# A change to a kernel

A Trainium2 kernel in raw Bass. Each change is traced through the code before it is run; then its result is given, and at the end why.

## The inputs

From the reference program:

~~~python
D_MODEL = 1024
BATCH = 1
SEQ = 1024
DEPTH = 1
GLA_HEADS = 4
GLA_DK = 64
GLA_DV = 128
GLA_RANK = 16
GLA_TAU = 16.0
GLA_CHUNK = 16
DIFF_HEADS = 4
DIFF_DH = 64
DIFF_DV = 2 * DIFF_DH
Q_BLOCK = 128
ALIBI_MAX_BIAS = 8.0
D_FF = 2816
EPS = 1e-6
N_BRANCH = 2
N_MOD = 9
GLA_KW = GLA_HEADS * GLA_DK
GLA_VW = GLA_HEADS * GLA_DV
DIFF_QW = DIFF_HEADS * 2 * DIFF_DH
DIFF_VW = DIFF_HEADS * DIFF_DV
IN_SIZES = (GLA_KW, GLA_KW, GLA_VW, GLA_VW, GLA_RANK, DIFF_QW, DIFF_QW, DIFF_VW, N_BRANCH * D_MODEL)
IN_COLS = GLA_KW * 2 + GLA_VW * 2 + GLA_RANK + DIFF_QW * 2 + DIFF_VW + N_BRANCH * D_MODEL
kernel_name = "hybrid_gla_diffattn_macaron_adaln"
_drawn_inputs = setup_inputs
def setup_inputs(seed: int = 0) -> dict:
    key = jax.random.key(seed)
    ks = jax.random.split(key, 24)
    L, D = DEPTH, D_MODEL
    nrm = jax.random.normal
    def gain(k, n):
        return 1.0 + 0.02 * nrm(k, (L, n), jnp.float32)
    return {
        "x": nrm(ks[0], (BATCH, SEQ, D), jnp.float32),
        "c": nrm(ks[1], (BATCH, D), jnp.float32),
        "w_ada": nrm(ks[2], (L, D, N_MOD * D), jnp.float32) * (0.5 * D ** -0.5),
        "b_ada": 0.02 * nrm(ks[3], (L, N_MOD * D), jnp.float32),
        "ffn1_norm": gain(ks[4], D),
        "ffn1_w_in": nrm(ks[5], (L, D, 2 * D_FF), jnp.float32) * D ** -0.5,
        "ffn1_w_out": nrm(ks[6], (L, D_FF, D), jnp.float32) * D_FF ** -0.5,
        "mix_norm": gain(ks[7], D),
        "w_in": nrm(ks[8], (L, D, IN_COLS), jnp.float32) * D ** -0.5,
        "gla_alpha_w2": nrm(ks[9], (L, GLA_RANK, GLA_KW), jnp.float32) * GLA_RANK ** -0.5,
        "gla_alpha_b": 0.1 * nrm(ks[10], (L, GLA_KW), jnp.float32),
        "gla_head_norm": gain(ks[11], GLA_DV),
        "diff_lq1": 0.1 * nrm(ks[12], (L, DIFF_DH), jnp.float32),
        "diff_lk1": 0.1 * nrm(ks[13], (L, DIFF_DH), jnp.float32),
        "diff_lq2": 0.1 * nrm(ks[14], (L, DIFF_DH), jnp.float32),
        "diff_lk2": 0.1 * nrm(ks[15], (L, DIFF_DH), jnp.float32),
        "diff_head_norm": gain(ks[16], DIFF_DV),
        "w_branch_a": nrm(ks[17], (L, GLA_VW, D), jnp.float32) * GLA_VW ** -0.5,
        "w_branch_b": nrm(ks[18], (L, DIFF_VW, D), jnp.float32) * DIFF_VW ** -0.5,
        "w_out": nrm(ks[19], (L, D, D), jnp.float32) * D ** -0.5,
        "ffn2_norm": gain(ks[20], D),
        "ffn2_w_in": nrm(ks[21], (L, D, 2 * D_FF), jnp.float32) * D ** -0.5,
        "ffn2_w_out": nrm(ks[22], (L, D_FF, D), jnp.float32) * D_FF ** -0.5,
        "final_norm": 1.0 + 0.02 * nrm(ks[23], (D,), jnp.float32),
    }
def setup_inputs(seed=0):
    import zlib
    import numpy as np
    out = dict(_drawn_inputs(seed))
    spreads = {}
    factors = {'b_ada': 2.951,
     'ffn1_norm': 8.0,
     'mix_norm': 8.0,
     'gla_alpha_b': 8.0,
     'gla_head_norm': 23.342,
     'diff_lq1': 7.387,
     'diff_lk1': 3.125,
     'diff_lq2': 64.0,
     'diff_lk2': 6.233,
     'diff_head_norm': 64.0,
     'ffn2_norm': 30.442,
     'final_norm': 8.42}
    for name, (base, spread) in spreads.items():
        noise = np.random.default_rng([zlib.crc32(name.encode()), seed]).standard_normal(out[name].shape)
        drawn = base * np.exp(spread * noise) if base else spread * noise
        out[name] = __import__('jax').numpy.asarray(drawn.astype(out[name].dtype))
    for name, factor in factors.items():
        out[name] = (out[name] * factor).astype(out[name].dtype)
    return out
~~~

## The kernel

This version passes the check below. Parts that the changes do not touch are left out, as marked.

~~~python
import numpy as np
import concourse.bass as bass
from concourse import mybir
from contextlib import ExitStack
F32 = mybir.dt.float32
F32R = mybir.dt.float32r
I32 = mybir.dt.int32
ALU = mybir.AluOpType
ACT = mybir.ActivationFunctionType
AX = mybir.AxisListType
P = 128
D = 1024
S = 1024
KT = D // P
TT = S // P
HALF = S // 2
# ... lines 17 to 39 left out
EC = (LEVELS + 2) * P
# ... lines 41 to 63 left out
def build_program(nc, a, out):
    ctx = ExitStack()
    with ctx:
        def sb(name, shape, dt=F32):
            return ctx.enter_context(nc.sbuf_tensor(name, shape, dt))
        def sem(name):
            return ctx.enter_context(nc.semaphore(name))
# ... lines 71 to 91 left out
        def at(st_, name, shape, dt=F32):
            return st_.enter_context(nc.sbuf_tensor(name, shape, dt))
# ... lines 94 to 102 left out
        with stage() as st_:
            at(st_, "pad_un", [P, (FRONT + 32 * 1024) // 4])
            unf = at(st_, "unf", [P, 4, 4, HALF])
            at(st_, "pad_t4", [P, (48 + 8) * 1024 // 4])
            t4_raw = at(st_, "t4_raw", [P, 4, HALF])
# ... lines 108 to 137 left out
        def un_place(n, hf, k):
            if n == 1:
                return un_b[piece(n, hf, k) % 4]
            return unf[:, hf + 2 * (k // 4), k % 4, :]
# ... lines 142 to 146 left out
        def u_place(n, hf, k):
            if n == 1:
                return u_hi[:, hf, k, :], u_lo[:, hf, k, :]
            hi, lo = block_of(hf, k // 4)
            return hi[:, k % 4, :], lo[:, k % 4, :]
        B00, B10, B11, T4 = block_of(0, 0), block_of(0, 1), block_of(1, 1), (t4[:, 0], t4[:, 1])
        T3, T2, T1 = (t32[:, 0], t32[:, 1]), (t32[:, 2], t32[:, 3]), (t1[:, 0], t1[:, 1])
# ... lines 154 to 184 left out
        mx = sm("mx", [P, 2, 2, 2])
        nmx = sm("nmx", [P, 2, 2])
        lsum = sm("lsum", [P, 2, 2])
        rec = sm("rec", [P, 2, 2])
        ratio = sm("ratio", [P, 2])
        y_hi = [rar[:, j * S:(j + 1) * S] for j in (0, 6, 1, 4)]
        y_lo = [rar[:, j * S:(j + 1) * S] for j in (2, 7, 3, 5)]
        z = [far[:, j * S:(j + 1) * S] for j in (6, 7, 5, 8, 0, 1, 2, 3)]
        sig_b = [far[:, 4 * S + j * HALF:4 * S + (j + 1) * HALF] for j in range(2)]
        h_dram = nc.dram_tensor("h_dram", (P, KT * S), F32).ap()
        ps = [ctx.enter_context(nc.psum_tensor(f"ps{i}", [P, HALF], F32)) for i in range(8)]
        def fm(name):
            return vecT[:, ROWS[name][0]:ROWS[name][1]]
        vec_in = sem("vec_in")
        const_ready = sem("const_ready")
        vec_t = sem("vec_t")
        vecT_ready = sem("vecT_ready")
        c_ready = sem("c_ready")
        x_in = [sem(f"x_in{j}") for j in range(TT)]
        x_t = sem("x_t")
        h_act = sem("h_act")
        ada_in = [sem(f"ada_in{j}") for j in range(KT)]
        ada_used = sem("ada_used")
        half_in = [sem(f"half_in{j}") for j in range(2)]
        half_used = sem("half_used")
        dsh_ready = sem("dsh_ready")
        gate_ready = sem("gate_ready")
        hs_high = sem("hs_high")
        hs_ready = sem("hs_ready")
        hs_used = sem("hs_used")
        combined = sem("combined")
        classic_done = sem("classic_done")
        p1_kept = sem("p1_kept")
        tile_step = sem("tile_step")
        t_dve = sem("t_dve")
        t_pool = sem("t_pool")
        thi_ready = sem("thi_ready")
        tlo_dve = sem("tlo_dve")
        tlo_pool = sem("tlo_pool")
        ada_sum = sem("ada_sum")
        mod_ready = sem("mod_ready")
        scale_ready = sem("scale_ready")
        w_in_sem = [sem(f"w_loaded{j}") for j in range(SLOTS)]
        w_go = sem("w_go")
        w_high = sem("w_high")
        w_split = sem("w_split")
        unit_done = sem("unit_done")
        sq_ready = sem("sq_ready")
        sq_used = sem("sq_used")
        ln_ready = sem("ln_ready")
        rstd_ready = sem("rstd_ready")
        un_ready = sem("un_ready")
        uhi_ready = sem("uhi_ready")
        un2_ready = sem("un2_ready")
        ulo_dve = sem("ulo_dve")
        ulo_pool = sem("ulo_pool")
        ms_done = sem("ms_done")
        out_half = sem("out_half")
        silu_ready = sem("silu_ready")
        prod_ready = sem("prod_ready")
        hhi_ready = sem("hhi_ready")
        hlo_ready = sem("hlo_ready")
        out_done = sem("out_done")
        acc_done = sem("acc_done")
        y_ready = sem("y_ready")
        low_init = sem("low_init")
        w2_in = sem("w2_in")
        lam_in = sem("lam_in")
        spill = sem("spill")
        low_ready = sem("low_ready")
        z_done = sem("z_done")
        abs_ready = sem("abs_ready")
        ez_ready = sem("ez_ready")
        lz_ready = sem("lz_ready")
# ... lines 259 to 388 left out
        def sq_count(n, hf, k):
            return n * 2 * KT + SQUARES[n].index((hf, k)) + 1
        def add_count(n, hf, k):
            return n * 2 * (KT - 1) + [t for t in SQUARES[n] if t[1] > 0].index((hf, k)) + 1
        def half_added(n, hf):
            return add_count(n, hf, KT - 1)
        def piece(n, hf, k):
            return (2 * n + hf) * KT + k
# ... lines 397 to 407 left out
            return x.rearrange("p (j two r) -> p j two r", two=2, r=P >> (l + 1))[:, :, 1, :]
        def blocks(x, l):
            return x.rearrange("p (j r) -> p j r", r=P >> (l + 1))
        POOL_LEVELS = 6
        def k_products(eng, t, c, levels):
            for l in levels:
                e = first_halves(ed[c][:, l * P:(l + 1) * P], l)
                mult = eng.tensor_tensor(e, e, first_halves(gk[c][:, tile(t)], l), ALU.mult)
            return mult
        def sum_cols(m):
            if isinstance(m, int) and m < 3:
                return (ps[7][:, 0:KT], ps[6][:, KT:2 * KT], ps[0][:, 0:KT])[m]
            return ps[7][:, 0:KT]
        def group_hs(f, g):
            return f * FFN_HS + 8 + 18 * (g - 1)
        def second_hs(f, g):
            return group_hs(f, g) + 11
        def down_hs(f, g):
            return group_hs(f, g + 1) + (0 if isinstance(g, int) and g == GROUPS - 1 else 7)
        def step(f, t, what):
            return STEPS * (f * (FT - CLASSIC) + t - CLASSIC) + what
        def hs_cols(n):
            return slice(n % 2 * HALF, (n % 2 + 1) * HALF)
        def raw_loads(f, r):
            return f * (FFN_LOADS + MIX_LOADS) + r // SLOTS + 1
        def mix_loads(u):
            return FFN_LOADS + u // SLOTS + 1
        def ffn_place(g, i, last):
            if last:
                return i // KT, i % KT
            return i // 4 % 2, 4 * (i // 8) + i % 4
        def outs_before(f, g):
            return f * (14 * (GROUPS - 1) + 15) + 14 * g
# ... lines 441 to 449 stand in the diff
            return {"T1": unf[:, 0, i], "T3": unf[:, 1, i], "T2": unf[:, 3, i], "T4": t4_raw[:, i]}[what]
        def t_place(what, i):
            hi, lo = {"T1": T1, "T2": T2, "T3": T3, "T4": T4}[what]
            return hi[:, i, :], lo[:, i, :]
        @block.sync
        def _(sp):
            def columns(u, w, c):
                if u < SLOTS:
                    sp.wait_ge(hs_ready, (188, 191, 192)[u])
                else:
                    sp.wait_ge(w_split, u - SLOTS + 1)
                sp.dma_start(w_raw[:, u % SLOTS, :].rearrange("p (k m) -> p k m", k=KT),
                             w[:, c].rearrange("(k p) m -> p k m", p=P)).then_inc(w_in_sem[u % SLOTS], 16)
            def ffn_columns(f, slot, c, freed):
                if freed is not None:
                    sp.wait_ge(hs_ready, freed)
                sp.dma_start(w_raw[:, slot, :].rearrange("p (k m) -> p k m", k=KT),
                             W_IN[f][:, c].rearrange("(k p) m -> p k m", p=P)).then_inc(w_in_sem[slot], 16)
            def gate_col(f, slot, t, freed):
                ffn_columns(f, slot, bass.ds(t * P, P), freed)
            def up_col(f, slot, t, freed):
                ffn_columns(f, slot, bass.ds(D_FF + t * P, P), freed)
            def out_rows(f, slot, t, freed):
                sp.wait_ge(hs_ready, freed)
                sp.dma_start(w_raw[:, slot, :], W_OUT[f][bass.ds(t * P, P), :]).then_inc(w_in_sem[slot], 16)
            def ada_whole(m, k):
                if m > 0:
                    sp.wait_ge(ada_used, KT * (m - 1) + k + 1)
                sp.dma_start(ada_full[:, k, :], a["w_ada"][0][k * P:(k + 1) * P, m * D:(m + 1) * D]
                             ).then_inc(ada_in[k], 16)
            def ada_piece(m, q):
                i = 2 * KT * (m - 3) + q
# ... lines 482 to 486 left out
            def ffn(f):
# ... lines 488 to 506 left out
                def body(g, m=None, more=True):
                    b = group_hs(f, g)
                    out_rows(f, 1, 2 * g - 1, b + 6)
                    gate_col(f, 2, 2 * g + 1, b + 7)
                    if m is not None:
                        ada_piece(m, 2)
                        ada_piece(m, 3)
                    up_col(f, 0, 2 * g + 1, b + 10)
                    if m is not None:
                        ada_piece(m, 4)
                    if more:
                        gate_col(f, 1, 2 * g + 2, b + 11)
                    else:
                        out_rows(f, 1, 2 * g, b + 11)
                    if m is not None:
                        for q in range(5, 12):
                            ada_piece(m, q)
                    if more:
                        up_col(f, 2, 2 * g + 2, b + 17)
                        out_rows(f, 0, 2 * g, b + 18)
                    else:
                        out_rows(f, 2, 2 * g + 1, b + 17)
                    if m is not None:
                        for q in range(12, 2 * KT):
                            ada_piece(m, q)
                        if not (isinstance(m, int) and m == N_MOD - 1):
                            ada_piece(m + 1, 0)
                            ada_piece(m + 1, 1)
                first = 1
                if f == 0:
                    first = N_MOD - 2
                    with sp.Fori(1, first - 1) as g:
                        body(g, g + 2)
                    body(first - 1, N_MOD - 1)
                with sp.Fori(first, GROUPS - 1) as g:
                    body(g)
                body(GROUPS - 1, more=False)
# ... lines 544 to 593 left out
        def _(pool):
# ... lines 595 to 628 left out
            def split_unit(u):
# ... lines 630 to 638 left out
                nc.gpsimd.tensor_tensor(w_lo[:, slot, :], w_raw[:, slot, :], w_hi[:, slot, :].bitcast(F32),
                                        ALU.subtract).then_inc(w_split, 1)
# ... lines 641 to 643 left out
            def classic_unit(f, c):
# ... lines 645 to 653 left out
                nc.gpsimd.tensor_tensor(w_lo[:, slot, :], w_raw[:, slot, :], w_hi[:, slot, :].bitcast(F32),
                                        ALU.subtract).then_inc(hs_ready, 2)
            def split_hs(n, ring, src):
                pool.wait_ge(hs_used, n - HS_SLOTS + 1)
                pool.sem_inc(w_go, 1)
                hi, lo = w_hi[:, ring // 2, hs_cols(ring)], w_lo[:, ring // 2, hs_cols(ring)]
                nc.gpsimd.tensor_scalar(hi, src, 1.0, 0.0, ALU.mult, ALU.add).then_inc(hs_high, 1)
                pool.wait_ge(hs_high, n + 1)
                nc.gpsimd.tensor_tensor(lo, src, hi.bitcast(F32), ALU.subtract).then_inc(hs_ready, 1)
            def adds(n, first=0, last=2 * KT):
                for hf, k in SQUARES[n][first:last]:
                    if k == 0:
                        continue
                    pool.wait_ge(sq_ready, sq_count(n, hf, k))
                    c = add_count(n, hf, k)
                    if k >= 2:
                        pool.wait_ge(sq_used, add_count(n, hf, k - 1))
                    nc.gpsimd.tensor_tensor(rstd[n][hf], rstd[n][hf], sq_b[n][c % 2], ALU.add).then_inc(sq_used, 1)
            def lows(n, hf, ks):
                for k in ks:
                    j = piece(n, hf, k)
                    hi, lo = u_place(n, hf, k)
                    pool.wait_ge(un2_ready, j // 2 + 1)
                    nc.gpsimd.tensor_tensor(lo, un_place(n, hf, k), hi.bitcast(F32), ALU.subtract).then_inc(ulo_pool, 1)
            def norm(n):
                if n == 0:
                    adds(n)
                    classic_unit(0, 0)
                    classic_unit(0, 1)
                    lows(n, 0, (1, 3, 5, 7))
                elif n == 1:
                    straight(0, 1)
                    adds(n)
                    lows(n, 0, (1, 3))
                    straight(1, 1)
                    lows(n, 0, (5, 7))
                else:
                    adds(n, 0, 14)
                    classic_unit(1, 0)
                    lows(n, 0, (1, 3))
                    adds(n, 14, 15)
                    lows(n, 0, (5,))
                    adds(n, 15)
                    lows(n, 0, (7,))
                    classic_unit(1, 1)
                lows(n, 1, (1, 3, 5, 7))
                if n == 1:
# ... lines 701 to 724 stand in the diff
                u0, u1 = [w_raw[:, up, j * HALF:(j + 1) * HALF] for j in range(2)]
                c = 4 * (f * (FT - CLASSIC) + t - CLASSIC)
                pool.wait_ge(w_in_sem[gate], 16 * loads[0])
                pool.wait_ge(w_in_sem[up], 16 * loads[1])
                split_hs(n, ring % HS_SLOTS, u0)
                nc.gpsimd.tensor_tensor(s1_raw[:], g0, g1, ALU.add).then_inc(combined, 1)
                nc.gpsimd.tensor_tensor(g0, u0, g0, ALU.subtract).then_inc(combined, 1)
                pool.wait_ge(combined, c + 2)
                nc.gpsimd.tensor_tensor(u0, s1_raw[:], u0, ALU.subtract).then_inc(combined, 1)
                pool.wait_ge(combined, c + 3)
                split_hs(n + 1, (ring + 1) % HS_SLOTS, u0)
                if midway is not None:
                    midway()
                split_hs(n + 2, (ring + 2) % HS_SLOTS, g0)
                split_hs(n + 3, (ring + 3) % HS_SLOTS, s1_raw[:])
                split_hs(n + 4, (ring + 4) % HS_SLOTS, u1)
                split_hs(n + 5, (ring + 5) % HS_SLOTS, g1)
                nc.gpsimd.tensor_tensor(u1, u1, u0, ALU.subtract).then_inc(combined, 1)
                pool.wait_ge(combined, c + 4)
                split_hs(n + 6, (ring + 6) % HS_SLOTS, u1)
            def out_tiles(n, ring, raw, loads):
                for j in range(2):
                    pool.wait_ge(w_in_sem[raw[j]], 16 * loads[j])
                for i in range(4):
# ... lines 749 to 767 stand in the diff
                out_tiles((f + 1) * FFN_HS - 4, 2, (1, 2), (l0, l0))
            norm(0)
            ffn(0)
            pool.wait_ge(mod_ready, N_MOD)
            nc.gpsimd.memset(low, 1.0).then_inc(low_init, 1)
            norm(1)
            straight(3, U_HEAD + SLOTS - 3)
            for t in range(TT):
                if t == 0:
                    pool.wait_ge(gqk_act, 4)
                    pool.wait_ge(gqk_dve, 4)
                for c in range(CT):
                    pool.wait_ge(piece_used, piece_at["E", t, c, 2] + 1)
                    k_products(pool, t, c, range(POOL_LEVELS)).then_inc(mult_pool, 1)
            pool.wait_ge(o_done, TT)
            nc.gpsimd.iota(bias_b, [[-1, S]], base=S - P, channel_multiplier=1,
                           allow_small_or_imprecise_dtypes=True).then_inc(bias_ready, 1)
            pool.wait_ge(bias_ready, 1)
            nc.gpsimd.tensor_scalar(bias_b, bias_b, -DIFF_DH ** 0.5 * 2.0 ** (-ALIBI / DIFF_H), 0.0, ALU.mult,
                                    ALU.add).then_inc(bias_ready, 1)
            pool.wait_ge(bias_ready, 2)
            nc.gpsimd.affine_select(out=bias_b, in_=bias_b, compare_op=ALU.is_ge, fill=-2e36, base=S - P,
                                    pattern=[[-1, S]], channel_multiplier=1).then_inc(bias_ready, 1)
            straight(U_HEAD + SLOTS, MIX_UNITS - U_HEAD - SLOTS)
            norm(2)
            ffn(1)
            adds(3)
        @block.scalar
        def _(act):
            def h_final(n, hf, k):
                if n == 0:
                    act.wait_ge(h_act, 8 * hf + 8)
# ... lines 800 to 806 left out
                    out_ = rstd[n][hf]
                    if k > 0:
                        c = add_count(n, hf, k)
                        if c > 2:
                            act.wait_ge(sq_used, c - 2)
                        out_ = sq_b[n][c % 2]
                    nc.scalar.activation(out_, h[:, k, half(hf)], ACT.Square).then_inc(sq_ready, 1)
            def root(n, hf):
                act.wait_ge(ms_done, 2 * n + hf + 1)
                nc.scalar.activation(rstd[n][hf], ps[2 + hf][:], ACT.Ln, bias=eps_c[:, 0:1],
                                     scale=1.0 / D).then_inc(ln_ready, 1)
                act.wait_ge(ln_ready, 2 * n + hf + 1)
                nc.scalar.activation(rstd[n][hf], rstd[n][hf], ACT.Exp, scale=-0.5).then_inc(rstd_ready, 1)
            def first_root(n, first=0):
                squares(n, first, FIRST_RSTD[n])
                root(n, 0)
                if n != 2:
                    squares(n, FIRST_RSTD[n], 2 * KT)
            def norm(n):
                for hf, k in by_half:
                    if n == 1 and (hf, k) == (0, 4):
                        root(n, 1)
                    if n == 2 and (hf, k) == (0, 4):
                        squares(n, 14, 15)
                    if n == 2 and (hf, k) == (1, 0):
                        squares(n, 15, 16)
                        root(n, 1)
                    j = piece(n, hf, k)
                    sh = mod[:, 3 * n * KT + k:3 * n * KT + k + 1]
                    act.wait_ge(un_ready, j + 1)
                    un = un_place(n, hf, k)
                    nc.scalar.activation(u_place(n, hf, k)[0], un, ACT.Identity, bias=sh).then_inc(uhi_ready, 1)
                    if k % 2:
# ... lines 840 to 849 stand in the diff
            def classic_silu(f, t, hf):
                if (t, hf) in ((0, 0), (1, 1)):
                    act.wait_ge(classic_done, 4 * f + 2 * t + 1)
                else:
                    act.wait_ge(hs_used, f * FFN_HS + 4 * t + 2)
                nc.scalar.activation((g0_b, g1_b)[hf], ps[4 - 4 * t + hf][:], ACT.Silu).then_inc(silu_ready, 1)
            def classic(f):
                def t_highs(what):
                    for i in range(4):
                        t_high(f, what, i)
                t_highs("T2")
                classic_silu(f, 0, 0)
                classic_silu(f, 0, 1)
                t_highs("T1")
                for hf in range(2):
                    act.wait_ge(prod_ready, 4 * f + hf + 1)
                    high(f, 0, 0, hf)
                t_highs("T3")
                act.wait_ge(hlo_ready, 2 * FT * f + 2)
                classic_silu(f, 1, 1)
# ... lines 870 to 877 stand in the diff
            def fast_tile(f, t, jj, n, freed):
                if not (isinstance(t, int) and t == CLASSIC):
                    act.wait_ge(tile_step, step(f, t - 1, PROD1))
                act.wait_ge(hs_used, n + 1)
                nc.scalar.activation(u2_b, ps[0][:], ACT.Copy).then_inc(p1_kept, 1)
                for hf, what in ((1, C11), (0, C10)):
                    act.wait_ge(tile_step, step(f, t, what))
                    g = (g0_b, g1_b)[hf]
                    nc.scalar.activation(g, g, ACT.Silu).then_inc(silu_ready, 1)
                act.wait_ge(hs_used, freed)
                for hf, what in ((0, PROD0), (1, PROD1)):
                    act.wait_ge(tile_step, step(f, t, what))
                    high(f, t, jj, hf)
            def ffn(f):
                classic(f)
                def body(g):
                    b = group_hs(f, g)
                    fast_tile(f, 2 * g, 0, b, b + 11)
                    fast_tile(f, 2 * g + 1, 1, b + 11, b + 11)
                body(1)
                with act.Fori(2, GROUPS) as g:
                    body(g)
            def copy(out_, in_, done, scale=1.0):
                nc.scalar.activation(out_, in_, ACT.Copy, scale=scale).then_inc(done, 1)
            def mixer():
                act.wait_ge(low_init, 1)
                act.wait_ge(unit_done, MB + U_GA + 1)
                for hf in range(2):
                    copy(low[0:GLA_RANK, half(hf)], ps[hf][0:GLA_RANK, :], low_ready)
                for b in range(4):
                    act.wait_ge(z_done, b + 1)
                    nc.scalar.activation(la_b[b], ps[4 + b][:], ACT.Abs).then_inc(abs_ready, 1)
                for b in range(4):
# ... lines 911 to 934 left out
                def decays(t, c):
                    for p in range(3):
                        n = piece_at["E", t, c, p]
                        act.wait_ge(piece_ready, n + 1)
                        lo, hi = p * HALF, min((p + 1) * HALF, EC)
                        e = nc.scalar.activation(ed[c][:, lo:hi], ps[4 + n % 2][:, 0:hi - lo], ACT.Exp)
# ... lines 941 to 1085 left out
                for br in range(2):
# ... lines 1087 to 1091 left out
                    for m in range(KT):
# ... lines 1093 to 1098 left out
                        for hf in range(2):
                            n = 2 * KT * br + 2 * m + hf
                            if early:
# ... lines 1102 to 1104 left out
                                continue
# ... lines 1106 to 1144 left out
        def _(dve):
# ... lines 1146 to 1159 left out
            def chunk_out(m):
                if isinstance(m, int) and m < 3:
                    dve.wait_ge(ada_used, KT * (m + 1))
# ... lines 1163 to 1177 left out
                                               mod[:, 5 * KT + m:5 * KT + m + 1], h[:, m, half(hf)],
                                               ALU.mult, ALU.add).then_inc(res_ready, 1)
            def norm(n):
                dve.wait_ge(scale_ready, n + 1)
                for i in range(2 * KT + 1):
                    if n == 2 and i in (4, 8):
                        out_residual(KT - 2 if i == 4 else KT - 1, 1)
                    if i < 2 * KT:
                        hf, k = by_half[i]
                        j = piece(n, hf, k)
                        if k == 0:
                            dve.wait_ge(rstd_ready, 2 * n + hf + 1)
                        if n == 1 and j >= 4:
                            dve.wait_ge(ulo_pool if k % 2 else ulo_dve, j // 2 - 1)
                        nc.vector.scalar_tensor_tensor(un_place(n, hf, k), h[:, k, half(hf)], scale_c[:, n, k:k + 1],
                                                       rstd[n][hf], ALU.mult, ALU.mult).then_inc(un_ready, 1)
                    if i >= 1:
                        hf, k = by_half[i - 1]
                        if k % 2 == 0:
                            j = piece(n, hf, k)
                            dve.wait_ge(uhi_ready, j + 1)
                            hi, lo = u_place(n, hf, k)
                            nc.vector.scalar_tensor_tensor(lo, un_place(n, hf, k),
                                                           mod[:, 3 * n * KT + k:3 * n * KT + k + 1],
                                                           hi.bitcast(F32), ALU.add, ALU.subtract).then_inc(ulo_dve, 1)
            def t_low(q, what, i):
                hi, lo = t_place(what, i)
                dve.wait_ge(thi_ready, thi_index(q, what, i))
                nc.vector.tensor_tensor(lo, t_raw_place(what, i), hi.bitcast(F32), ALU.subtract).then_inc(tlo_dve, 1)
            def token_sums(q):
                sh = 6 * q * KT + 4
                nc.vector.tensor_tensor(dsh[:, q, :], mod[:, sh:sh + 4], mod[:, sh - 4:sh], ALU.subtract).then_inc(dsh_ready, 1)
# ... lines 1210 to 1217 stand in the diff
                                                   ALU.subtract).then_inc(t_dve, 1)
                    dve.wait_ge(t_dve, t_index(q, "T1", i))
                    nc.vector.scalar_tensor_tensor(u11, u11, shift, u00, ALU.add, ALU.subtract).then_inc(t_dve, 1)
                    dve.wait_ge(t_dve, t_index(q, "T2", i))
# ... lines 1222 to 1228 stand in the diff
                nc.vector.tensor_tensor(hid_lo[:, jj, half(hf)], (g0_b, g1_b)[hf],
                                        hid_hi[:, jj, half(hf)].bitcast(F32), ALU.subtract).then_inc(hlo_ready, 1)
            def classic_prod(f, t, hf):
                dve.wait_ge(silu_ready, 2 * FT * f + 2 * t + (hf if t == 0 else 1 - hf) + 1)
                if (t, hf) in ((0, 0), (1, 1)):
                    dve.wait_ge(classic_done, 4 * f + 2 * t + 2)
                else:
                    dve.wait_ge(hs_used, f * FFN_HS + 4 * t + 4)
                g = (g0_b, g1_b)[hf]
                nc.vector.tensor_tensor(g, g, ps[4 - 4 * t + 2 + hf][:], ALU.mult).then_inc(prod_ready, 1)
            def classic(f):
                t_lows(f, "T2")
                classic_prod(f, 0, 0)
                classic_prod(f, 0, 1)
                t_lows(f, "T1")
                low(f, 0, 0, 0)
                low(f, 0, 0, 1)
                t_lows(f, "T3")
                classic_prod(f, 1, 1)
                t_lows(f, "T4")
                classic_prod(f, 1, 0)
                low(f, 1, 1, 0)
                low(f, 1, 1, 1)
            def fast_tile(f, t, n, piece_of, m=None):
                k = f * (FT - CLASSIC) + t - CLASSIC
                s_ = 2 * (f * FT + t)
                dve.wait_ge(p1_kept, k + 1)
                dve.wait_ge(hs_used, n + 2)
                nc.vector.tensor_tensor(u2_b, u2_b, ps[1][:], ALU.add).then_inc(tile_step, 1)
                piece_of()
                dve.wait_ge(tile_step, step(f, t, U2))
                dve.wait_ge(hs_used, n + 3)
                nc.vector.tensor_tensor(u3_b, u2_b, ps[3][:], ALU.add).then_inc(tile_step, 1)
# ... lines 1262 to 1288 left out
            def ffn(f):
# ... lines 1290 to 1295 left out
                token_sums(f)
                classic(f)
                def body(g, sums=False, m=None):
                    left = iter(range(2 * KT if m is not None else 0))
                    def piece_of():
                        q = next(left, None)
                        if q is not None:
                            ada_piece(m, q)
                    b = group_hs(f, g)
                    fast_tile(f, 2 * g, b, piece_of, g + 1 if sums else None)
                    residual(f, g - 1, False, piece_of)
                    for hf in range(2):
                        low(f, 2 * g, 0, hf)
                    fast_tile(f, 2 * g + 1, b + 11, piece_of)
                    for hf in range(2):
                        low(f, 2 * g + 1, 1, hf)
                    for q in range(2 * KT):
                        piece_of()
                first = 2
                if f == 0:
                    body(1, False, 3)
                    first = N_MOD - 2
                    with dve.Fori(2, first) as g:
                        body(g, True, g + 2)
                    body(first, True)
                    first += 1
                else:
                    body(1)
                with dve.Fori(first, GROUPS) as g:
                    body(g)
# ... lines 1326 to 1330 left out
            def low_part(out_, x, hi, done):
                nc.vector.tensor_tensor(out_, x, hi.bitcast(F32), ALU.subtract).then_inc(done, 1)
            def low_scaled(out_, x, scale, hi, done):
                nc.vector.scalar_tensor_tensor(out_, x, scale, hi.bitcast(F32), ALU.mult, ALU.subtract).then_inc(done, 1)
            def mixer():
                for b in range(4):
                    dve.wait_ge(lz_ready, b + 1)
                    nc.vector.scalar_tensor_tensor(la_b[b], ps[4 + b][:], 0.0, la_b[b], ALU.min,
                                                   ALU.subtract).then_inc(la_ready, 1)
# ... lines 1340 to 1407 left out
                for t in range(TT):
# ... lines 1409 to 1418 left out
                    if t % 2:
                        what, hf = FIRST[t // 2]
                        lo, hi = (dk_lo, dk_hi) if what == "k" else (dq_lo, dq_hi)
                        dve.wait_ge(dqhi, t // 2 + 1)
                        nc.vector.tensor_tensor(lo[:, half(hf)], ps[1][:], hi[:, half(hf)].bitcast(F32),
                                                ALU.subtract).then_inc(dqlo, 1)
# ... lines 1425 to 1592 left out
            nc.vector.tensor_tensor(lams[:, 4:5], lams[:, 3:4], lams[:, 2:3], ALU.subtract).then_inc(lam_ready, 1)
# ... lines 1594 to 1620 left out
        def _(pe):
# ... lines 1622 to 1628 left out
            def first_units():
                for hf in range(2):
                    for i in range(2):
                        pe.wait_ge(w_split, i + 1)
                        for k in range(KT):
                            if i == 0:
                                j = piece(1, hf, k)
                                pe.wait_ge(ulo_pool if k % 2 else ulo_dve, j // 2 + 1)
# ... lines 1637 to 1642 left out
            def chunk_piece(m, k):
# ... lines 1644 to 1647 left out
                mm.then_inc(ada_used, 1)
# ... lines 1649 to 1665 left out
            def classic(f, t):
                n = 2 * f
                for hf in ((0, 1), (1, 0))[t]:
                    for i in range(2):
                        unit = 2 * t + i
                        pe.wait_ge(hs_ready, f * FFN_HS + 2 * unit + 2)
                        if f == 0 and (t, hf, i) == (1, 0, 0):
                            pe.wait_ge(mod_ready, 3)
                        for k in range(KT):
                            if t == 0 and i == 0:
                                j = piece(n, hf, k)
                                pe.wait_ge(ulo_pool if k % 2 else ulo_dve, j // 2 + 1)
                            hi, lo = block_of(hf, k // 4)
                            mm = three(ps[4 - 4 * t + 2 * i + hf][:],
                                       (w_hi[:, unit % SLOTS, tile(k)], w_lo[:, unit % SLOTS, tile(k)]),
                                       (hi[:, k % 4, :], lo[:, k % 4, :]), k == 0, k == KT - 1)
                            if (t, hf, i, k) == (0, 0, 0, 3) and n == 2:
                                mean_square(n, 1)
                            if f == 0 and (t, hf, i) == (0, 0, 0) and k >= 2:
                                chunk_piece(2, k - 2)
                        if f == 0 and (t, hf, i) == (0, 0, 1):
                            chunk_piece(2, KT - 2)
                            chunk_piece(2, KT - 1)
                        if hf == (1, 0)[t]:
                            mm.then_inc(hs_used, 2)
                        else:
                            mm.then_inc(classic_done, 1)
            def product(n, ring, block, bank, first):
                pe.wait_ge(hs_ready, n + 1)
                ring = ring % HS_SLOTS
                hi, lo = block
                for k in range(4):
                    c = slice(ring % 2 * HALF + k * P, ring % 2 * HALF + (k + 1) * P)
                    w = (w_hi[:, ring // 2, c], w_lo[:, ring // 2, c])
                    for q, (i, x) in enumerate(((0, hi), (0, lo), (1, hi))):
                        mm = nc.tensor.matmul(ps[bank][:], w[i], x[:, k, :], start=(first and k == 0 and q == 0),
# ... lines 1702 to 1711 stand in the diff
                    pe.wait_ge(prod_ready, 4 * f + 4)
                else:
                    pe.wait_ge(tile_step, step(f, t - 1, PROD0))
                product(n, ring, B00, 0, True)
                if fresh:
                    sums_in(f, t, "T2")
                product(n + 1, ring + 1, T2, 1, True)
                if fresh:
                    sums_in(f, t, "T3")
                product(n + 2, ring + 2, T3, 3, True)
                if fresh:
                    sums_in(f, t, "T4")
                else:
                    pe.wait_ge(tile_step, step(f, t - 1, C01))
                product(n + 3, ring + 3, T1, 2, True)
                if sums is not None:
                    sums()
                k = f * (FT - CLASSIC) + t - CLASSIC
                pe.wait_ge(p1_kept, k + 1)
                product(n + 4, ring + 4, B10, 0, False)
                pe.wait_ge(tile_step, step(f, t, U3))
                product(n + 5, ring + 5, T4, 3, True)
                pe.wait_ge(tile_step, step(f, t, C11))
                product(n + 6, ring + 6, B11, 2, False)
            def down(f, g, n, ring, norm=None):
                last = norm is not None
                def part(i, j):
                    hf, m = ffn_place(g, i, last)
                    r = (ring + 2 * (m // 4) + j) % HS_SLOTS
                    c = slice(r % 2 * HALF + m % 4 * P, r % 2 * HALF + (m % 4 + 1) * P)
                    for q, (w, x) in enumerate(((w_hi, hid_hi), (w_hi, hid_lo), (w_lo, hid_hi))):
                        mm = nc.tensor.matmul(ps[4 + i % 4][:], w[:, r // 2, c], x[:, j, half(hf)],
                                              start=(j == 0 and q == 0), stop=(j == 1 and q == 2))
# ... lines 1745 to 1769 left out
            def ffn(f):
                classic(f, 0)
                classic(f, 1)
                def body(g, sums=False):
                    n = group_hs(f, g)
                    def add_columns():
                        pe.wait_ge(acc_done, DOWN * (f * GROUPS + g - 1))
                        column_sums(g + 1)
                    fast_tile(f, 2 * g, n, 2, add_columns if sums else None)
                    if sums:
                        pe.wait_ge(mod_ready, g + 2)
                    down(f, g - 1, n + 7, 3)
                    fast_tile(f, 2 * g + 1, n + 11, 1)
                first = 2
                if f == 0:
                    body(1)
                    first = N_MOD - 1
                    with pe.Fori(2, first) as g:
                        body(g, True)
                else:
                    body(1)
                with pe.Fori(first, GROUPS) as g:
                    body(g)
                down(f, GROUPS - 1, (f + 1) * FFN_HS - 4, 2, 2 * f + 1)
            def mixer():
# ... lines 1795 to 1834 left out
                def decays(t, c):
                    for p in range(3):
                        n = piece_at["E", t, c, p]
                        free_piece(n)
                        lo, hi = p * HALF, min((p + 1) * HALF, EC)
                        for q, la in enumerate((la_hi, la_lo)):
                            mm = nc.tensor.matmul(ps[4 + n % 2][:, 0:hi - lo], la[:, t, tile(c)], cum[:, lo:hi],
# ... lines 1842 to 2142 left out
~~~

## The check

Each version is built for the chip and then run in the instruction-level simulator with its race detector on. The run must end, and the outputs must be finite and agree with the reference within bounds. A version can fail by a data race, a semaphore race, a deadlock, NaN or inf, wrong values, a read of memory that it has not written, or a refusal by the build. The simulator fills memory that was never written with NaN and refuses most reads of bytes that still belong to an earlier tile.

## Change 1, to the kernel above

~~~diff
--- before.py
+++ after.py
@@ -441,9 +441,9 @@
         def out_count(f, g, i, last):
             return outs_before(f, g) + i + 1 - (1 if not last and i > 7 else 0)
         def t_index(q, what, i):
-            return 8 * q + 4 * (i // 2) + ("T1", "T3", "T2", "T4").index(what) + 1
+            return 16 * q + 4 * i + ("T1", "T3", "T2", "T4").index(what) + 1
         def tlo_index(q, what, i):
-            return 8 * q + 2 * ("T2", "T1", "T3", "T4").index(what) + i // 2 + 1
+            return 16 * q + 4 * ("T2", "T1", "T3", "T4").index(what) + i + 1
         def thi_index(q, what, i):
             return 16 * q + 4 * ("T2", "T1", "T3", "T4").index(what) + i + 1
         def t_raw_place(what, i):
@@ -701,24 +701,6 @@
                     straight(2, 1)
                 else:
                     classic_unit(n // 2, 2)
-            def t_low(q, what, i):
-                hi, lo = t_place(what, i)
-                pool.wait_ge(thi_ready, thi_index(q, what, i))
-                nc.gpsimd.tensor_tensor(lo, t_raw_place(what, i), hi.bitcast(F32), ALU.subtract).then_inc(tlo_pool, 1)
-            def token_sums(q):
-                pool.wait_ge(uhi_ready, piece(2 * q, 1, KT - 1) + 1)
-                pool.wait_ge(un2_ready, piece(2 * q, 1, KT - 1) // 2 + 1)
-                for i in (1, 3):
-                    u00, u01, u10, u11 = [unf[:, j, i] for j in range(4)]
-                    nc.gpsimd.tensor_tensor(u00, u01, u00, ALU.subtract).then_inc(t_pool, 1)
-                    nc.gpsimd.tensor_tensor(u01, u11, u01, ALU.subtract).then_inc(t_pool, 1)
-                    pool.wait_ge(t_pool, t_index(q, "T1", i))
-                    nc.gpsimd.tensor_tensor(u11, u11, u00, ALU.subtract).then_inc(t_pool, 1)
-                    pool.wait_ge(t_pool, t_index(q, "T2", i))
-                    nc.gpsimd.tensor_tensor(t4_raw[:, i], u10, u11, ALU.subtract).then_inc(t_pool, 1)
-                for what in ("T2", "T1", "T3"):
-                    for i in (1, 3):
-                        t_low(q, what, i)
             def fast_tile(f, t, n, ring, gate, loads, midway=None):
                 up = (gate + 1) % SLOTS
                 g0, g1 = [w_raw[:, gate, j * HALF:(j + 1) * HALF] for j in range(2)]
@@ -749,19 +731,13 @@
                     split_hs(n + i, (ring + i) % HS_SLOTS, w_raw[:, raw[i % 2], i // 2 * HALF:(i // 2 + 1) * HALF])
             def ffn(f):
                 classic_unit(f, 3)
-                if f == 0:
-                    pool.wait_ge(ada_used, 3 * KT)
-                token_sums(f)
-                def t4_lows():
-                    for i in (1, 3):
-                        t_low(f, "T4", i)
                 def body(g, midway=None):
                     b = group_hs(f, g)
                     l0 = f * (FFN_LOADS + MIX_LOADS) + 2 * g
                     fast_tile(f, 2 * g, b, 2, 1, (l0, l0), midway)
                     out_tiles(b + 7, 3, (0, 1), (l0 + 1, l0 + 1))
                     fast_tile(f, 2 * g + 1, b + 11, 1, 2, (l0 + 1, l0 + 2))
-                body(1, t4_lows)
+                body(1)
                 with pool.Fori(2, GROUPS) as g:
                     body(g)
                 l0 = f * (FFN_LOADS + MIX_LOADS) + 2 * GROUPS
@@ -840,10 +816,9 @@
                         act.wait_ge(uhi_ready, j + 1)
                         nc.scalar.activation(un, un, ACT.Identity, bias=sh).then_inc(un2_ready, 1)
             def t_high(q, what, i):
-                done = t_pool if i % 2 else t_dve
-                act.wait_ge(done, t_index(q, "T4" if what == "T2" else what, i))
+                act.wait_ge(t_dve, t_index(q, "T4" if what == "T2" else what, i))
                 if what == "T3":
-                    act.wait_ge(tlo_pool if i % 2 else tlo_dve, tlo_index(q, "T1", i))
+                    act.wait_ge(tlo_dve, tlo_index(q, "T1", i))
                 nc.scalar.activation(t_place(what, i)[0], t_raw_place(what, i), ACT.Copy).then_inc(thi_ready, 1)
             def high(f, t, jj, hf):
                 nc.scalar.activation(hid_hi[:, jj, half(hf)], (g0_b, g1_b)[hf], ACT.Copy).then_inc(hhi_ready, 1)
@@ -870,8 +845,7 @@
                 act.wait_ge(classic_done, 4 * f + 4)
                 t_highs("T4")
                 classic_silu(f, 1, 0)
-                act.wait_ge(tlo_dve, 8 * f + 8)
-                act.wait_ge(tlo_pool, 8 * f + 8)
+                act.wait_ge(tlo_dve, 16 * f + 16)
                 act.wait_ge(prod_ready, 4 * f + 4)
                 for hf in range(2):
                     high(f, 1, 1, hf)
@@ -1210,8 +1184,17 @@
                 dve.wait_ge(dsh_ready, q + 1)
                 dve.wait_ge(uhi_ready, piece(2 * q, 1, KT - 1) + 1)
                 dve.wait_ge(un_ready, piece(2 * q, 1, KT - 1) + 1)
-                for i in (0, 2):
+                dve.wait_ge(un2_ready, piece(2 * q, 1, KT - 1) // 2 + 1)
+                for i in range(4):
                     u00, u01, u10, u11 = [unf[:, j, i] for j in range(4)]
+                    if i % 2:
+                        nc.vector.tensor_tensor(u00, u01, u00, ALU.subtract).then_inc(t_dve, 1)
+                        nc.vector.tensor_tensor(u01, u11, u01, ALU.subtract).then_inc(t_dve, 1)
+                        dve.wait_ge(t_dve, t_index(q, "T1", i))
+                        nc.vector.tensor_tensor(u11, u11, u00, ALU.subtract).then_inc(t_dve, 1)
+                        dve.wait_ge(t_dve, t_index(q, "T2", i))
+                        nc.vector.tensor_tensor(t4_raw[:, i], u10, u11, ALU.subtract).then_inc(t_dve, 1)
+                        continue
                     shift = mod[:, sh + i:sh + i + 1]
                     nc.vector.tensor_tensor(u00, u01, u00, ALU.subtract).then_inc(t_dve, 1)
                     nc.vector.scalar_tensor_tensor(u01, u11, dsh[:, q, i:i + 1], u01, ALU.add,
@@ -1222,7 +1205,7 @@
                     nc.vector.scalar_tensor_tensor(t4_raw[:, i], u10, shift, u11, ALU.add,
                                                    ALU.subtract).then_inc(t_dve, 1)
             def t_lows(q, what):
-                for i in (0, 2):
+                for i in range(4):
                     t_low(q, what, i)
             def low(f, t, jj, hf):
                 dve.wait_ge(hhi_ready, 2 * (f * FT + t) + hf + 1)
@@ -1702,10 +1685,8 @@
                                               stop=(k == 3 and q == 2), skip_group_check=True)
                 mm.then_inc(hs_used, 1)
             def sums_in(f, t, what):
-                for i in (0, 2):
+                for i in range(4):
                     pe.wait_ge(tlo_dve, tlo_index(f, what, i))
-                for i in (1, 3):
-                    pe.wait_ge(tlo_pool, tlo_index(f, what, i))
             def fast_tile(f, t, n, ring, sums=None):
                 fresh = isinstance(t, int) and t == CLASSIC
                 if fresh:
~~~

### Trace

1. The hunks in order.
 - `t_index`, `tlo_index`: stride 16 per `q`, four tiles `i`, for `t_dve` and `tlo_dve`.
 - Pool: `t_low` and `token_sums` are removed, with their waits on `thi_ready`, `uhi_ready`, `un2_ready` and `t_pool`. They wrote odd tiles of `unf`, `t4_raw` and the T low parts.
 - Pool `ffn`: the wait `ada_used, 3 * KT` and `t4_lows` go; `body(1)` has no midway.
 - ACT `t_high`: waits only on `t_dve` and `tlo_dve`.
 - ACT `classic`: one wait, `tlo_dve, 16 * f + 16`.
 - DVE `token_sums`: gains an `un2_ready` wait and tiles 1 and 3, written in place in `unf` and `t4_raw`.
 - DVE `t_lows`: four tiles.
 - PE `sums_in`: four waits on `tlo_dve`.

2. Do the `t_dve` counts match? For each `i` DVE issues u00 (T1), u01 (T3), u11 (T2), then `t4_raw` (T4). With q=0, i=0 gives 1 to 4, i=1 gives 5 to 8, i=3 gives 13 to 16; q=1 starts at 17. `t_index(0,"T1",1)` = 4+0+1 = 5 and `t_index(0,"T2",1)` = 7. For i=3, T4 is 12+3+1 = 16. All agree. All increments come from one queue.

3. Do the `tlo_dve` counts match? `classic` calls `t_lows` in the order T2, T1, T3, T4, four each: 1–4, 5–8, 9–12, 13–16. `tlo_index(0,"T4",3)` = 12+3+1 = 16, and ACT's wait for 16f+16 is the last of them. `thi_index` was already 16 per q and ACT's order T2, T1, T3, T4 is unchanged.

4. Can the new order deadlock? DVE finishes `token_sums` before it needs any `thi_ready`. ACT's T2 highs need T4 of each tile, up to 16, which `token_sums` supplies. ACT's T3 highs need T1 lows, counts 5 to 8; DVE issues these after `classic_prod(f, 0, 0)` and `(f, 0, 1)`, whose silus ACT issues before its T1 highs. ACT's T4 highs precede `classic_silu(f, 1, 0)`; DVE's T4 lows precede `classic_prod(f, 1, 0)`. The wait for 16 stands after that silu, so no cycle appears among the printed lines.

5. Are the operands legal? All new DVE operations are fp32 SBUF `tensor_tensor` with two inputs and full partitions, so both inputs start in the same quadrant.

6. Do the odd tiles hold the right content? For odd k, ACT runs `activation(un, un, ACT.Identity, bias=sh).then_inc(un2_ready, 1)`, so the shift is already in. Plain differences are therefore right: T1 = u01−u00, T3 = u11−u01, T2 = u11−T1, T4 = u10−T2. The new wait is `piece(2q,1,7)//2+1`: for q=0, 15//2+1 = 8, the eighth and last odd piece of norm 0. Read after ACT's write is closed.

7. Who else reads the odd tiles before they are overwritten? Pool `lows`: `tensor_tensor(lo, un_place(n, hf, k), hi.bitcast(F32), ALU.subtract).then_inc(ulo_pool, 1)` with k in 1, 3, 5, 7. For n=0, `un_place` is `unf[:, hf + 2*(k//4), k%4]`: hf=1, k=1 is `unf[:,1,1]`; k=3 is `unf[:,1,3]`; k=5 is `unf[:,3,1]`; k=7 is `unf[:,3,3]`. In the passing version the odd overwrites were on Pool behind these reads, tile for tile on the same partitions. Now DVE does `u01 = u11 - u01` into `unf[:,1,1]` and `u11 = u11 - u00` into `unf[:,3,1]`, then the same for i=3.

8. Does any DVE wait cover those reads? The printed waits in `token_sums` are `dsh_ready`, `uhi_ready`, `un_ready`, `un2_ready` and `t_dve`. `dsh_ready` and `t_dve` are DVE's own; `uhi_ready` and `un2_ready` are ACT's, raised before the Pool read, because Pool itself waits `un2_ready, j // 2 + 1`. When `un2_ready` reaches 8, Pool's low for piece 15 is merely allowed to start. DVE's earlier waits on `ulo_pool` stand under `if n == 1`, so they do not serve n=0 or n=2.

9. Could PE carry the order? PE waits on `ulo_pool` in `classic`. `ada_used` at 24 follows chunk 2, which PE finishes in the (t, hf, i) = (0, 0, 1) unit, after only the hf=0 pieces, `ulo_pool` ≥ 4. The hf=1 lows, counts 5 to 8, are awaited by PE later, in hf=1. So even if DVE runs `chunk_out(2)` first, whose `ada_used` wait is printed for m<3, `unf[:,1,1]`, `[:,1,3]`, `[:,3,1]` and `[:,3,3]` stay uncovered. For f=1 no such chunk exists at all. Lines 1290–1295 are left out; nothing printed places a `ulo_pool` wait there, and the old DVE code, touching even tiles only, had no need of one.

10. Does engine timing order it instead? The Trainium skill's overview states that engines run in parallel and synchronise only through semaphores. Pool's last low and DVE's i=3 overwrite of `unf[:,3,3]` are simply unordered, though some DVE operations lie between.

11. Remaining places: the dropped `ada_used` wait protected Pool's `t4_raw` writes, presumably; DVE already wrote even tiles of `t4_raw` under its own, partly unseen, order. `body(1)` without midway only drops lows now issued by DVE. PE's `sums_in` reads are covered by step 3.

12. Weighing: counts, values and progress hold. The fault is a write after read: DVE overwrites odd `unf` tiles that Pool's hf=1 lows read, with no semaphore from Pool to DVE. It is present in both feed-forward parts and is met first in the first one. The race detector should report it as a data race before any value is compared.

Verdict before the run: it fails with a data race (chance of passing: 6 in 100).

### Result

The version failed with a data race.

~~~text
RaceCondition: Single-core race (core 0)
WRITE(unf) without proper synchronization with prior op READ(unf) which is Pool instruction #80, but this WRITE is only synchronized with Pool instructions through #79.
Prior Instruction I-802 :  PL TensorTensor wait:S[un2_ready]>=5 out=[dt.float32r@t4_set+2560:[[4096, 128], [1, 512]]] in=[dt.float32@unf_set+2560:[[8192, 128], [1, 512]], dt.float32@t4_set+512:[[4096, 128], [1, 512]]] op=AluOpType.subtract  update:S[ulo_pool]++1
Current Instruction I-3858 : DVE TensorTensor out=[dt.float32@unf_set+2560:[[8192, 128], [1, 512]]] in=[dt.float32@unf_set+6656:[[8192, 128], [1, 512]], dt.float32@unf_set+2560:[[8192, 128], [1, 512]]] op=AluOpType.subtract  update:S[t_dve]++1
~~~

## Trying a fix

Steps 7 and 8 found it: the message's Pool #80, waiting `un2_ready` for 5, reads `unf[:,1,1]` (`unf_set+2560`), while DVE I-3858 overwrites it, synchronized only through #79. `token_sums` must wait for all eight `ulo_pool` counts per norm, covering i=1 and i=3.

~~~diff
--- before.py
+++ after.py
@@ -1186,4 +1186,5 @@
                 dve.wait_ge(un_ready, piece(2 * q, 1, KT - 1) + 1)
                 dve.wait_ge(un2_ready, piece(2 * q, 1, KT - 1) // 2 + 1)
+                dve.wait_ge(ulo_pool, piece(2 * q, 1, KT - 1) // 2 + 1)
                 for i in range(4):
                     u00, u01, u10, u11 = [unf[:, j, i] for j in range(4)]
~~~

The wait is for 8 at q=0 and 24 at q=1, the last odd piece of norms 0 and 2, so every Pool low finishes before DVE overwrites. Those lows need only norm results issued earlier, so no cycle shows. The remaining risk is Pool's removed waits on `ada_used` and `thi_ready`, which may have ordered accesses in left-out lines; DVE's even tiles make that less likely. Chance of passing: 83 in 100.

The patched version passed the check.

The run confirms that the race is gone and no second fault shows in the check; the patched version was not run on a chip. The patch cures the fault. It orders a little more than the fault needs: even tile i=0, free of these reads, also waits, though the wait could stand before i=1. The `un2_ready` wait is now implied. "Need only norm results" is too narrow: in Pool's queue `classic_unit(0, 0)`, partly left out above, also precedes the lows; that this closes no cycle is shown by the passing run, not by the printed lines.

## Why change 1 failed

The rule comes from the Trainium skill's architecture overview: engines run in parallel and only semaphores order them across queues. A wait on the semaphore that allows a read to start does not show that the read has ended. Before the change Pool did these odd overwrites itself, behind its own reads on the same partitions. After it, a chip could give Pool overwritten data; the version was not run on one.

The trace in hindsight. The trace's forecast of a data race was right, and steps 7 and 8 decided it. Step 9's doubt about left-out lines is settled for q=0: no hidden wait reached the first hf=1 low. Its `ulo_pool` ≥ 4 for hf=0 fits an ordering that stops just before that low, likely at the last hf=0 one. The race claimed for the second feed-forward part was not shown, since the failing run stopped in the first. Step 11 guesses ("presumably") what the dropped `ada_used` wait protected; the patched version passes without it in the Pool code.

To carry over. When writes move from one engine to another, list the old engine's accesses to those bytes that stood ahead of them in its own queue. Each needs an order that starts from its end: a wait on a semaphore raised once it is done, made by the new engine itself or passed on through another engine's wait. A wait on the semaphore that only lets the access start gives no such order.
